# A change to a kernel

A Trainium2 kernel in Tile. Each change is traced through the code before it is run; then its result is given, and at the end why.

## The inputs

From the reference program:

~~~python
D_MODEL = 1024
BATCH = 1
SEQ = 512
DEPTH = 1
CHUNK = 64
Q_BLOCK = 128
TOKEN_BLOCK = 128
EPS = 1e-6
SB_HEADS = 8
SB_HEAD_DIM = 64
SB_WIDTH = SB_HEADS * SB_HEAD_DIM
MLA_HEADS = 8
MLA_NOPE_DIM = 64
MLA_ROPE_DIM = 32
MLA_QK_DIM = MLA_NOPE_DIM + MLA_ROPE_DIM
MLA_V_DIM = 64
MLA_Q_RANK = 384
MLA_KV_RANK = 256
MLA_WIDTH = MLA_HEADS * MLA_V_DIM
ROPE_THETA = 10000.0
MIX_WIDTH = SB_WIDTH + MLA_WIDTH
IN_SPLITS = (SB_WIDTH, 2 * SB_WIDTH, 3 * SB_WIDTH,
             3 * SB_WIDTH + MLA_Q_RANK,
             3 * SB_WIDTH + MLA_Q_RANK + MLA_KV_RANK)
IN_PROJ_WIDTH = 3 * SB_WIDTH + MLA_Q_RANK + MLA_KV_RANK + MLA_ROPE_DIM
PEER_HEADS = 8
PEER_N_KEYS = 128
PEER_N_EXPERTS = PEER_N_KEYS * PEER_N_KEYS
PEER_KEY_DIM = 256
PEER_HALF_DIM = PEER_KEY_DIM // 2
PEER_TOPK = 16
kernel_name = "hybrid_stickbreak_mla_peer_block"
_drawn_inputs = setup_inputs
def setup_inputs(seed: int = 0) -> dict:
    key = jax.random.key(seed)
    ks = jax.random.split(key, 20)
    f32 = jnp.float32
    def w(k_, shape, fan_in):
        return jax.random.normal(k_, shape, f32) * (fan_in ** -0.5)
    def gain(k_, shape):
        return 1.0 + 0.02 * jax.random.normal(k_, shape, f32)
    x = jax.random.normal(ks[0], (BATCH, SEQ, D_MODEL), f32)
    offset = jax.random.randint(ks[1], (BATCH, 1), 0, 1024, dtype=jnp.int32)
    positions = (offset + jnp.arange(SEQ, dtype=jnp.int32)[None, :]).astype(jnp.int32)
    return {
        "x": x,
        "positions": positions,
        "attn_norm": gain(ks[2], (DEPTH, D_MODEL)),
        "w_in": w(ks[3], (DEPTH, D_MODEL, IN_PROJ_WIDTH), D_MODEL),
        "cq_norm": gain(ks[4], (DEPTH, MLA_Q_RANK)),
        "w_uq": w(ks[5], (DEPTH, MLA_Q_RANK, MLA_HEADS * MLA_QK_DIM), MLA_Q_RANK),
        "ckv_norm": gain(ks[6], (DEPTH, MLA_KV_RANK)),
        "w_ukv": w(ks[7], (DEPTH, MLA_KV_RANK, MLA_HEADS * (MLA_NOPE_DIM + MLA_V_DIM)), MLA_KV_RANK),
        "q_norm": gain(ks[8], (DEPTH, MLA_QK_DIM)),
        "k_norm": gain(ks[9], (DEPTH, MLA_QK_DIM)),
        "sb_out_norm": gain(ks[10], (DEPTH, SB_WIDTH)),
        "mla_out_norm": gain(ks[11], (DEPTH, MLA_WIDTH)),
        "w_o": w(ks[12], (DEPTH, MIX_WIDTH, D_MODEL), MIX_WIDTH),
        "ffn_norm": gain(ks[13], (DEPTH, D_MODEL)),
        "peer_w_q": w(ks[14], (DEPTH, D_MODEL, PEER_HEADS * PEER_KEY_DIM), D_MODEL),
        "peer_sub_keys": w(ks[15], (DEPTH, 2, PEER_HEADS, PEER_N_KEYS, PEER_HALF_DIM), PEER_HALF_DIM),
        "peer_u": w(ks[16], (DEPTH, PEER_N_EXPERTS, D_MODEL), D_MODEL),
        "peer_v": w(ks[17], (DEPTH, PEER_N_EXPERTS, D_MODEL), D_MODEL),
    }
def setup_inputs(seed=0):
    import zlib
    import numpy as np
    out = dict(_drawn_inputs(seed))
    spreads = {}
    factors = {'attn_norm': 2.757,
     'cq_norm': 5.894,
     'ckv_norm': 3.828,
     'q_norm': 5.18,
     'k_norm': 5.21,
     'sb_out_norm': 5.402,
     'mla_out_norm': 5.436,
     'ffn_norm': 8.0,
     'peer_w_q': 5.32,
     'peer_sub_keys': 5.305,
     'peer_u': 5.844,
     'peer_v': 5.285}
    for name, (base, spread) in spreads.items():
        noise = np.random.default_rng([zlib.crc32(name.encode()), seed]).standard_normal(out[name].shape)
        drawn = base * np.exp(spread * noise) if base else spread * noise
        out[name] = __import__('jax').numpy.asarray(drawn.astype(out[name].dtype))
    for name, factor in factors.items():
        out[name] = (out[name] * factor).astype(out[name].dtype)
    return out
~~~

## The kernel

This version passes the check below. Parts that the changes do not touch are left out, as marked.

~~~python
import math
from contextlib import ExitStack
import numpy as np
import concourse.bacc as _bacc
import concourse.bass as bass
import concourse.tile as tile
from concourse import mybir
from concourse._compat import with_exitstack
from concourse.bass_utils import run_bass_kernel_spmd
F32 = mybir.dt.float32
F32R = mybir.dt.float32r
BF16 = mybir.dt.bfloat16
F16 = mybir.dt.float16
I32 = mybir.dt.int32
U32 = mybir.dt.uint32
AF = mybir.ActivationFunctionType
OP = mybir.AluOpType
AX = mybir.AxisListType
PS = bass.MemoryType.PSUM
P = 128
S = 512
D = 1024
KD = D // P
H = 8
NB = S // P
EPS = 1e-6
BIG = 1.0e30
NEG = -3.0e38
NKEY = 128
TOPK = 16
SLOTS = H * TOPK
TD = 384
GB = TD // P
GRP = 4
NG = NKEY // GRP
TB = 32
NTB = TD // TB
EQ = 8
LOC = {0: (0, 0), 1: (1, 0), 3: (1, 384), 2: (2, 0)}
BANKS = {"po": "o", "pl": "o", "pt": "t", "pm": "t", "y0": "x", "y1": "x", "y2": "x", "x0": "x", "x1": "x", "x2": "x"}
NBUF = {"o": 1, "t": 2, "x": 2}
CHUNKS = ((0, 512, (0,)), (1, 512, (1, 3)), (2, 256, (2,)))
LAG = 3
AHEAD = 100
GAHEAD = 300
MNB = 1
WB = 4
NW = 3
NR = 3
BEFORE = 76
STASH = 72
SCB = 4
EM0 = "ss0 lh0".split()
EM = "lm0 ss0 lh1 lo-1 sw0 lw0 so0".split()
ZB = 2
ORD0 = "x0 x1 x2 w1 x3 x4 x5 x6 x7 t".split()
ORD1 = "h0 wg0 l0 wg1 h1 wm0 l1 h2 wm1 l2 h3 l3 wh1 h4 wl1 l4 s0 h5 l5 s1 h6 l6 s2 h7 l7 s3 s4 s5 s6 s7".split()
WARM = 13
POOLQ = (1, 1)
POOLU = range(0, 32)
RATE = (0.5, 1.6, 1.05, 1.05, 0.5)
SEGS = ((0, 2, 16, 0), (2, 2, 8, 32), (4, 4, 4, 48), (8, 8, 2, 64))
NCAND = 80
GSCALE = 2.0 ** 15
QS = ((0, 5), (5, 8))
TWO_PI = 2.0 * math.pi
C1 = 6.28125
C2 = 0.0019350051879882812
C3 = TWO_PI - C1 - C2
MAGIC = 12582912.0
@with_exitstack
def hybrid_block(ctx: ExitStack, tc: tile.TileContext, A, out, out2, dbg=None, stop=None):
    nc = tc.nc
    dbg = dbg or {}
    def dump(name, ap):
        if name in dbg:
            nc.sync.dma_start(dbg[name], ap)
    def pool(stack, name, bufs=1, **kw):
        return stack.enter_context(tc.tile_pool(name=name, bufs=bufs, reuse_waits="tile", **kw))
    def copy_act(o, i, scale=1.0):
        return nc.scalar.activation(o, i, AF.Copy, scale=scale)
    keep = tc.keep_in_program_order
    def split(hi, lo, src, eng=None, fixed=False):
        a = copy_act(hi, src)
        if eng is nc.gpsimd:
            n = src.shape[-1] // 2
            for k in (slice(0, n), slice(n, 2 * n)):
                eng.tensor_sub(lo[:, k], src[:, k], hi[:, k].bitcast(F32))
            return
        b = nc.vector.tensor_sub(lo, src, hi.bitcast(F32))
        if fixed:
            keep(a)
            keep(b)
    def mm3(ps, wh, wl, xh, xl, start, stop):
        nc.tensor.matmul(ps, wh, xh, start=start, stop=False)
        nc.tensor.matmul(ps, wh, xl, start=False, stop=False)
        nc.tensor.matmul(ps, wl, xh, start=False, stop=stop)
    def wloader(ws, cap, nw=2, nr=3):
        def raw_load(src, n, name):
            raw = ws.tile([P, cap], F32, name=f"{name}_r", tag="wr", bufs=nr)[:, 0:n]
            nc.sync.dma_start(raw, src)
            return raw
        def wload(src, n, m, name, eng=None, fixed=False):
            with tc.high_priority(offset=AHEAD):
                return wload_(src, n, m, name, eng, fixed)
        def wload_(src, n, m, name, eng, fixed):
            return wsplit(raw_load(src, n * m, name), n, m, name, eng, fixed)
        def wparts(n, m, name):
            return [ws.tile([P, cap], F32R, name=f"{name}_{t}", tag=f"w{t}", bufs=nw)[:, 0:n * m] for t in "hl"]
        def wsplit(raw, n, m, name, eng=None, fixed=False):
            hi, lo = wparts(n, m, name)
            split(hi, lo, raw, eng, fixed)
            return wm3d((hi, lo), m)
        def wm3d(w, m):
            return [t.rearrange("p (n m) -> p n m", m=m) for t in w]
        return wload, raw_load, wparts, wm3d
    def ssum(acc, x, k):
        if k == 0:
            nc.gpsimd.tensor_copy(acc, x)
        else:
            nc.gpsimd.tensor_add(acc, acc, x)
    def rsqrt(pl, ps, n, tag, shape, into=None, fixed=False):
        v = pl.tile(shape, F32, name=f"rv_{tag}", tag=f"rv{shape[-1]}", bufs=1)
        nc.vector.tensor_scalar(v, ps, 1.0 / n, EPS, op0=OP.mult, op1=OP.add)
        r = (into or pl).tile(shape, F32, name=f"rr_{tag}", tag=f"rr_{tag}", bufs=1)
        a = nc.scalar.activation(r, v, AF.Ln)
        if fixed:
            keep(a)
        nc.scalar.activation(r, r, AF.Exp, scale=-0.5)
        nc.vector.scalar_tensor_tensor(v, v, -0.5, r, op0=OP.mult, op1=OP.mult)
        nc.vector.tensor_mul(v, v, r)
        nc.vector.scalar_tensor_tensor(r, v, 1.5, r, op0=OP.add, op1=OP.mult)
        return r
    cp = pool(ctx, "const")
    at = ctx.enter_context(ExitStack())
    ac = pool(at, "attc")
    def const(shape, dt, name, pl=ac):
        return pl.tile(shape, dt, name=name)
    gains = const([P, 31], F32, "gains", cp)
    g_attn, g_ffn = gains[:, 0:8], gains[:, 8:16]
    g_cq, g_ckv = gains[:, 16:19], gains[:, 19:21]
    g_sb, g_mla = gains[:, 21:25], gains[:, 25:29]
    g_q, g_k = gains[0:96, 29:30], gains[0:96, 30:31]
    ident = const([P, P], F32, "ident", cp)
    identb = const([P, P], BF16, "identb")
    ones = const([P, P], F32, "ones", cp)
    ntri = const([P, P], F32R, "ntri")
    causal = const([P, P], BF16, "causal")
    nones = const([P, P], F32R, "nones")
    nc.vector.memset(ones, 1.0)
    nc.gpsimd.affine_select(ident, ones, pattern=[[-1, P]], compare_op=OP.is_equal, fill=0.0,
                            base=0, channel_multiplier=1)
    def tables(tp, rows, posi):
        posf = tp.tile([P, NB], F32, name="posf")
        keep(nc.vector.tensor_copy(posf, posi))
        ang = tp.tile([P, NB, 16], F32, name="ang")
        rk = tp.tile([P, NB, 16], F32, name="rk")
        keep(nc.vector.tensor_mul(ang, posf[:, :, None].to_broadcast([P, NB, 16]),
                                  rows[:, None, 0:16].to_broadcast([P, NB, 16])))
        keep(nc.vector.tensor_scalar(rk, ang, 1.0 / TWO_PI, MAGIC, op0=OP.mult, op1=OP.add))
        keep(nc.vector.tensor_scalar(rk, rk, -MAGIC, None, op0=OP.add))
        for c in (C1, C2, C3):
            keep(nc.vector.scalar_tensor_tensor(ang, rk, -c, ang, op0=OP.mult, op1=OP.add))
        keep(nc.vector.tensor_scalar(ang, ang, math.pi, -math.pi, op0=OP.min, op1=OP.max))
        sin = tp.tile([P, NB, 16], F32, name="sin")
        cos = tp.tile([P, NB, 16], F32, name="cos")
        nsin = tp.tile([P, NB, 16], F32, name="nsin")
        hpi = tp.tile([P, 1], F32, name="hpi")
        nc.vector.memset(hpi, math.pi / 2)
        keep(nc.vector.scalar_tensor_tensor(cos, ang, -1.0, ang, op0=OP.mult, op1=OP.max))
        keep(nc.scalar.activation(sin, ang, AF.Sin))
        keep(nc.scalar.activation(cos, cos, AF.Sin, scale=-1.0, bias=hpi))
        def finish():
            keep(nc.scalar.preload_act_table_set("natural_log_exp_and_others"))
            products(tp, rows, sin, cos, nsin)
        return finish
    def products(tp, rows, sin, cos, nsin):
        nc.vector.tensor_scalar(nsin, sin, -1.0, None, op0=OP.mult)
        for tab, o in ((tabq, 16), (tabk, 48)):
            for half in range(2):
                hs = slice(16 * half, 16 * half + 16)
                g1 = rows[:, None, o + 16 * half:o + 16 * half + 16].to_broadcast([P, NB, 16])
                g2 = rows[:, None, o + 16 - 16 * half:o + 32 - 16 * half].to_broadcast([P, NB, 16])
                nc.vector.tensor_mul(tab[:, 0, :, hs], cos, g1)
                nc.vector.tensor_mul(tab[:, 1, :, hs], nsin if half == 0 else sin, g2)
        tri = tp.tile([P, P], F32, name="tri")
        nc.gpsimd.affine_select(tri, ones, pattern=[[-1, P]], compare_op=OP.is_ge, fill=0.0,
                                base=0, channel_multiplier=1)
        nc.vector.tensor_copy(identb, ident)
        nc.vector.tensor_scalar(ntri, tri, -1.0, None, op0=OP.mult)
        nc.vector.tensor_scalar(causal, tri, -BIG, None, op0=OP.mult)
        nc.vector.tensor_scalar(nones, ones, -1.0, None, op0=OP.mult)
    ap_ = pool(at, "stick")
    sbv = ap_.tile([P, NB, S], F32, name="sbv")
    sbq_h = ap_.tile([P, 4, S], F32R, name="sbq_h")
    sbq_l = ap_.tile([P, 4, S], F32R, name="sbq_l")
    sbk_h = ap_.tile([P, 4, S], F32R, name="sbk_h")
    sbk_l = ap_.tile([P, 4, S], F32R, name="sbk_l")
    def halves(h):
        par = h % 2
        return slice(64 * par, 64 * par + 64), slice(64 - 64 * par, 128 - 64 * par)
    la = at.enter_context(ExitStack())
    lp = pool(la, "latent")
    tabq = lp.tile([P, 2, NB, 32], F32, name="tabq")
    tabk = lp.tile([P, 2, NB, 32], F32, name="tabk")
    kp = lp.tile([P, NB, 32], F32, name="kp")
    kr = lp.tile([P, NB, 32], F32, name="kr")
    skp = lp.tile([P, NB], F32, name="skp")
# ... lines 209 to 211 left out
    with ExitStack() as pr:
        pp = pool(pr, "proj", side="right")
        ws = pool(pr, "wstream", side="right")
        wload, raw_load, wparts, wm3d = wloader(ws, KD * P)
        hh = pp.tile([P, KD, S], F32R, name="hh")
        hl = pp.tile([P, KD, S], F32R, name="hl")
        xs = [lp.tile([P, 4, S], F32, name=f"xs{j}", tag=f"xs{j}") for j in range(2)]
        xs = [xs[kk // 4][:, kk % 4] for kk in range(KD)]
        rows = pp.tile([P, 80], F32, name="rows")
        posi = pp.tile([P, NB], I32, name="posi")
        raws = {}
        with tc.high_priority(offset=5 * AHEAD):
            raws[0] = ws.tile([P, KD * P], F32, name="wm0_r", tag="wr", bufs=3)
            nc.scalar.dma_start(gains, A["gains"])
            for half in range(2):
                nc.scalar.dma_start(raws[0][:, 512 * half:512 * half + 512], A["wm"][0][:, 4 * half:4 * half + 4])
            for step in ORD0:
                if step == "t":
                    nc.sync.dma_start(posi, A["pos"])
                    nc.sync.dma_start(rows, A["rows"].to_broadcast([P, 80]))
                elif step[0] == "w":
                    raws[int(step[1])] = raw_load(A["wm"][int(step[1])], KD * P, f"wm{step[1]}")
                else:
                    nc.sync.dma_start(xs[int(step[1])], A["xT"][:, int(step[1])])
        psq = pz.tile([P, S], F32, name="psq", tag="z0")
        sqs = pp.tile([P, S], F32, name="sqs", tag="sqs", bufs=1)
        idle = pp.tile([P, S], BF16, name="idle")
        nc.gpsimd.memset(idle, 0.0)
        warm = pz.tile([P, S], F32, name="warm", tag="z2")
        for k in range(WARM):
            nc.tensor.matmul(warm, idle[:, 0:P], idle, start=True, stop=True)
        wm = {0: wparts(KD, P, "wm0")}
        for step in ORD1:
            what, k = step[:-1], int(step[-1])
            half = slice(512 * k, 512 * k + 512)
            if what == "h":
                keep(copy_act(hh[:, k], xs[k], scale=g_attn[:, k:k + 1]))
            elif what == "l":
                keep(nc.vector.scalar_tensor_tensor(hl[:, k], xs[k], g_attn[:, k:k + 1], hh[:, k].bitcast(F32),
                                                    op0=OP.mult, op1=OP.subtract))
            elif what == "wg":
                keep(copy_act(wm[0][0][:, half], raws[0][:, half]))
            elif what == "wm":
                keep(nc.vector.tensor_sub(wm[0][1][:, half], raws[0][:, half], wm[0][0][:, half].bitcast(F32)))
            elif what == "s":
                sq = pp.tile([P, S], F32, name="sq", tag="sq", bufs=2)
                keep(nc.scalar.activation(sq, xs[k], AF.Square))
                ssum(sqs, sq, k)
            elif what == "wh":
                wm[k] = wparts(KD, P, f"wm{k}")
                keep(copy_act(wm[k][0], raws[k]))
            else:
                keep(nc.vector.tensor_sub(wm[k][1], raws[k], wm[k][0].bitcast(F32)))
        wm = {k: wm3d(w, P) for k, w in wm.items()}
        def project(w, name):
            ps = pm.tile([P, S], F32, name=f"ps_{name}", tag="mm")
            for kk in range(KD):
                mm3(ps, w[0][:, kk], w[1][:, kk], hh[:, kk], hl[:, kk], kk == 0, kk == KD - 1)
            return ps
        def lowrank_raw(pss, name):
            n = len(pss)
            raw = pp.tile([P, n, S], F32, name=f"{name}_raw")
            sqs = pp.tile([P, S], F32, name=f"sqs{name}")
            for m in range(n):
                nc.vector.tensor_mul(raw[:, m], pss[m], rs)
                sq = pp.tile([P, S], F32, name="sq", tag="sq", bufs=2)
                nc.scalar.activation(sq, raw[:, m], AF.Square)
                ssum(sqs, sq, m)
            return raw, sqs
        def lowrank(raw, sqs, n, width, gain, name):
            pv = pz.tile([P, S], F32, name=f"{name}_v", tag="z2")
            nc.tensor.matmul(pv, ones, sqs, start=True, stop=True)
            r = rsqrt(pp, pv, width, name, [P, S])
            hi = lp.tile([P, n, S], F32R, name=f"{name}_h")
            lo = lp.tile([P, n, S], F32R, name=f"{name}_l")
            for m in range(n):
                nc.vector.scalar_tensor_tensor(raw[:, m], raw[:, m], gain[:, m:m + 1], r, op0=OP.mult, op1=OP.mult)
                split(hi[:, m], lo[:, m], raw[:, m])
            return hi, lo
        pss = [project(wm[m] if m in wm else wload(A["wm"][m], KD, P, f"wm{m}"), f"c{m}") for m in range(3)]
        tables(pp, rows, posi)()
        nc.tensor.matmul(psq, ones, sqs, start=True, stop=True)
        rs = rsqrt(pp, psq, D, "x", [P, S])
        cq = lowrank_raw(pss, "cq")
        pss = [project(wload(A["wm"][m], KD, P, f"wm{m}"), f"c{m}") for m in (3, 4)]
        ptr = pz.tile([P, S], F32, name="ptr", tag="z1")
        for b in range(NB):
            nc.tensor.transpose(ptr[:, b * P:(b + 1) * P], rs[:, b * P:(b + 1) * P], ident)
        rcol = pp.tile([P, NB], F32, name="rcol")
        nc.vector.tensor_copy(rcol, ptr[:, ::P])
        ckv = lowrank_raw(pss, "ckv")
        with ExitStack() as wv_:
            vp = pool(wv_, "wv", bufs=4)
            for j in range(2):
                js = slice(272 * j, 272 * j + 272)
                pv = [pm.tile([P, 272], F32, name=f"pv{b}{j}", tag="mm") for b in range(NB)]
                for kk in range(KD):
                    wvh = vp.tile([P, 272], F32R, name=f"wvh{j}{kk}", tag="wvh")
                    wvl = vp.tile([P, 272], F32R, name=f"wvl{j}{kk}", tag="wvl")
                    split(wvh, wvl, raw_load(A["wv"][:, kk, js], 272, f"wv{j}{kk}"))
                    st, sp = kk == 0, kk == KD - 1
                    if (j, kk) == (0, 1):
# ... lines 314 to 321 left out
                for b in range(NB):
                    if j == 0:
                        copy_act(sbv[:, b, 0:272], pv[b], scale=rcol[:, b:b + 1])
                    else:
                        copy_act(sbv[:, b, 272:512], pv[b][:, 0:240], scale=rcol[:, b:b + 1])
                        copy_act(kp[:, b], pv[b][:, 240:272], scale=rcol[:, b:b + 1])
        dump("sbv", sbv)
        w2 = la.enter_context(ExitStack())
        w2p = pool(w2, "w2")
        wqh = w2p.tile([P, 3, 768], F32R, name="wqh")
        wql = w2p.tile([P, 3, 768], F32R, name="wql")
        wkh = lp.tile([P, 2, 1024], F32R, name="wkh", tag="xs0")
        wkl = lp.tile([P, 2, 1024], F32R, name="wkl", tag="xs1")
        for m in range(8):
            ps = project(wload(A["wqk"][m], KD, P, f"wqk{m}"), f"qk{m}")
            t = pp.tile([P, S], F32, name="qkt", tag="qkt", bufs=2)
            if m % 2 == 0:
                nc.vector.scalar_tensor_tensor(t, ps, 0.125, rs, op0=OP.mult, op1=OP.mult)
                split(sbq_h[:, m // 2], sbq_l[:, m // 2], t)
            else:
                nc.vector.tensor_mul(t, ps, rs)
                split(sbk_h[:, m // 2], sbk_l[:, m // 2], t)
            if m < 3:
                split(wqh[:, m], wql[:, m], raw_load(A["wuq"][:, m], 768, f"wuq{m}"))
            elif m < 5:
                split(wkh[:, m - 3], wkl[:, m - 3], raw_load(A["wukv"][:, m - 3], 1024, f"wukv{m}"))
    om = ctx.enter_context(ExitStack())
    op_ = pool(om, "mixed", side="right")
    mixh = [op_.tile([P, 4, S], F32R, name=f"mixh{j}") for j in range(2)]
    mixl = [op_.tile([P, 4, S], F32R, name=f"mixl{j}") for j in range(2)]
    osq = [op_.tile([P, S], F32, name=f"osq{j}") for j in range(2)]
    rs_ = [None, None]
    wo, pairs = {}, {}
    def mixed(j, m, fixed=False):
        pt = pairs[j]
        hi, lo, gm = mixh[j][:, m], mixl[j][:, m], (g_sb, g_mla)[j][:, m:m + 1]
        a = copy_act(hi, pt, scale=gm)
        b = nc.vector.scalar_tensor_tensor(lo, pt, gm, hi.bitcast(F32), op0=OP.mult, op1=OP.subtract)
        if fixed:
            keep(a)
            keep(b)
    ml = at.enter_context(ExitStack())
    mp = pool(ml, "heads", side="right")
    qn = mp.tile([P, NB, H, 96], F32, name="qn")
    kn = mp.tile([P, NB, H, 96], F32, name="kn")
    vm = mp.tile([P, NB, H, 64], F32, name="vm")
    def rotate(pl, dst, src, tab, shape, nm, eng=nc.vector):
        u = pl.tile(shape, F32, name=f"ru{nm}", tag=f"ru{len(shape)}", bufs=2)
        w = pl.tile(shape, F32, name=f"rw{nm}", tag=f"rw{len(shape)}", bufs=2)
        half = shape[:-1] + [16]
        eng.tensor_mul(w[..., 0:16], src[..., 16:32], tab[1][..., 0:16].to_broadcast(half))
        eng.tensor_mul(w[..., 16:32], src[..., 0:16], tab[1][..., 16:32].to_broadcast(half))
        eng.tensor_mul(u, src, tab[0].to_broadcast(shape))
        eng.tensor_add(dst, u, w)
    def mmz(z, o, lhsT, rhs, start=False):
        nc.tensor.matmul(z[:, o:o + rhs.shape[-1]], lhsT, rhs, start=start, stop=False, skip_group_check=True)
    st_, stacks = {}, {}
    def stack_tiles(pl, k):
        t = [pl.tile([P, S], F32R, name=f"{nm}{k}") for nm in ("k2", "q2", "q0")]
        nc.gpsimd.memset(t[2][halves(k + 1)[0]].bitcast(F32), 0.0)
        return t
    def stack(h, t):
        own, other = halves(h)
        m = h // 2
        for k, rows, src in ((0, own, sbk_h), (0, other, sbk_l), (1, own, sbq_h), (1, other, sbq_h), (2, own, sbq_l)):
            nc.sync.dma_start(t[k][rows].bitcast(F32), src[own, m].bitcast(F32))
        stacks[h] = t
    def stick_scores(h, pl, tp):
        k2, q2, q0 = stacks.pop(h)
        z = [pz.tile([P, S], F32, name=f"z{h}{c}", tag=f"z{c}") for c in range(3)]
        sh, sl = {}, {}
        for c, cn, sbs in CHUNKS:
            for sb in sbs:
# ... lines 395 to 397 left out
                mmz(z[c], o, k2[:, ks], q0[:, t0:])
                mmz(z[c], o, identb, causal)
            w = tp.tile([P, S], F32, name=f"w{h}{c}", tag="w", bufs=WB if h else 1)[:, 0:cn]
            sh[c] = pl.tile([P, cn], F32R, name=f"sh{h}{c}", tag=f"sh{c}", bufs=1)
            sl[c] = pl.tile([P, cn], F32R, name=f"sl{h}{c}", tag=f"sl{c}", bufs=1)
# ... lines 403 to 405 left out
            nc.vector.scalar_tensor_tensor(w, z[c][:, 0:cn], 0.0, w, op0=OP.max, op1=OP.add)
            split(sh[c], sl[c], w)
        st_[h] = (z, sh, sl)
    early = pool(ml, "early", side="right")
    stk = [stack_tiles(early, 0)]
    stack(0, stk[0])
    with ExitStack() as pr:
        pp = pool(pr, "headt", side="right")
        sq = pp.tile([P, NB, 32], F32, name="sqp")
        nc.scalar.activation(sq, kp, AF.Square)
        nc.vector.reduce_sum(skp, sq, axis=AX.X)
        rotate(pp, kr, kp, (tabk[:, 0], tabk[:, 1]), [P, NB, 32], "k")
        for b in range(NB):
            if b == ZB and "ss0" in EM0:
                stick_scores(0, early, early)
            bs = slice(b * P, (b + 1) * P)
            pq = [pm.tile([P, 96 * (h1 - h0)], F32, name=f"pq{b}{h0}", tag="mm") for h0, h1 in QS]
            for m in range(3):
                for j, (h0, h1) in enumerate(QS):
                    js = slice(96 * h0, 96 * h1)
                    nc.tensor.matmul(pq[j], cq[0][:, m, bs], wqh[:, m, js], start=(m == 0), stop=False)
                    nc.tensor.matmul(pq[j], cq[1][:, m, bs], wqh[:, m, js], start=False, stop=False)
                    nc.tensor.matmul(pq[j], cq[0][:, m, bs], wql[:, m, js], start=False, stop=(m == 2))
            pk = [pm.tile([P, S], F32, name=f"pk{b}{j}", tag="mm") for j in range(2)]
# ... lines 430 to 435 left out
            sq = pp.tile([P, H, 96], F32, name="sqq", tag="sqq", bufs=2)
            for j, (h0, h1) in enumerate(QS):
                nc.scalar.activation(sq[:, h0:h1], pq[j].rearrange("p (h d) -> p h d", d=96), AF.Square)
            sk = pp.tile([P, H, 64], F32, name="sqk", tag="sqk", bufs=2)
            pkk = pk[0].rearrange("p (h d) -> p h d", d=64)
            nc.scalar.activation(sk, pkk, AF.Square)
            ss = pp.tile([P, 2 * H], F32, name="ss", tag="ss", bufs=2)
            nc.vector.reduce_sum(ss[:, 0:H], sq, axis=AX.X)
            nc.vector.reduce_sum(ss[:, H:], sk, axis=AX.X)
            nc.vector.tensor_scalar(ss[:, H:], ss[:, H:], skp[:, b:b + 1], None, op0=OP.add)
            r = rsqrt(pp, ss, 96, f"qk{b}", [P, 2 * H])
            last = b == NB - 1
            eng = nc.vector if last else nc.gpsimd
            for j, (h0, h1) in enumerate(QS):
                nc.vector.tensor_mul(qn[:, b, h0:h1], pq[j].rearrange("p (h d) -> p h d", d=96),
                                     r[:, h0:h1, None].to_broadcast([P, h1 - h0, 96]))
            rotate(pp, qn[:, b, :, 64:96], qn[:, b, :, 64:96], (tabq[:, 0, b, None], tabq[:, 1, b, None]),
                   [P, H, 32], f"q{b}", eng)
            nc.vector.tensor_mul(kn[:, b, :, 0:64], pkk, r[:, H:, None].to_broadcast([P, H, 64]))
            eng.tensor_mul(kn[:, b, :, 64:96], kr[:, b, None, :].to_broadcast([P, H, 32]),
                           r[:, H:, None].to_broadcast([P, H, 32]))
            copy_act(vm[:, b], pk[1].rearrange("p (h d) -> p h d", d=64))
    la.close()
    pj.close()
    with ExitStack() as aa:
        tp = pool(aa, "att_t", bufs=2)
        pa = pool(aa, "pa", bufs=1, space=PS)
        ax = pool(aa, "att_x")
        aug = ax.tile([104, S], F32, name="aug")
        augk = tp.tile([P, S], F32, name="augk", tag="w", bufs=WB)
        nc.sync.dma_start(aug[96:104], A["aug"][:, 0])
        nc.sync.dma_start(augk[96:104], A["aug"][:, 1])
        qa = [ax.tile([104, S], F32R, name=f"qa{k}") for k in range(2)]
        ka = [ax.tile([104, S], F32R, name=f"ka{k}") for k in range(2)]
        mxp = [ax.tile([P, 104], F32, name=f"mxp{k}") for k in range(2)]
        for k in range(2):
            nc.gpsimd.memset(mxp[k][:, 0:96], 0.0)
            nc.gpsimd.memset(mxp[k][:, 96:100], 1.0)
            nc.vector.tensor_copy(qa[k][96:104], aug[96:104])
            nc.vector.tensor_copy(ka[k][96:104], augk[96:104])
        stk.append(stack_tiles(ax, 1))
        stack(1, stk[1])
        def bank(nm, shape=None):
            tag = BANKS[nm[:2]]
            return pa.tile(shape or [P, S], F32, name=nm, tag=tag, bufs=NBUF[tag])
        def stick_weights(h):
            z, sh, sl = st_[h]
            a = {}
            for c, cn, sbs in CHUNKS:
                for part in (sh, sl):
                    mmz(z[c], 0, ntri, part[c])
                for sb in sbs:
                    for jb in range(sb + 1, NB):
                        cj, o = LOC[jb]
                        for part in (sh, sl):
                            mmz(z[c], LOC[sb][1] + (jb - sb) * P, nones, part[cj][:, o:o + (NB - jb) * P])
                a[c] = tp.tile([P, cn], F32, name=f"a{h}{c}", tag=f"a{c}")
                nc.scalar.activation(a[c], z[c][:, 0:cn], AF.Exp)
            st_[h] = a
        def stick_out(h):
            hs, a = slice(h * 64, (h + 1) * 64), st_.pop(h)
            own, other = halves(h)
            if h % 2 == 0:
                pl = op_ if h == H - 2 else tp
                pairs[0] = pl.tile([P, S], F32, name=f"pair0{h}", tag="pair0", bufs=1)
            o = pairs[0][own]
            po = bank(f"po{h}")
            for sb, rows in ((0, other), (1, own), (2, own), (3, other)):
                c, k = LOC[sb]
                nc.tensor.matmul(po[rows, sb * P:], sbv[:, sb, hs], a[c][:, k:k + (NB - sb) * P],
                                 start=(sb < 2), stop=(sb >= 2), skip_group_check=True)
            copy_act(o, po[other])
            nc.vector.tensor_add(o[:, P:], o[:, P:], po[own, P:])
            pair_done(0, h)
        def pair_done(j, h):
            if h % 2 == 0:
                return
            if h < H - 1:
                mixed(j, h // 2)
            if h == 1:
                nc.scalar.activation(osq[j], pairs[j], AF.Square)
            else:
                sq = tp.tile([P, S], F32, name=f"sq{j}{h}", tag=f"sq{j}", bufs=1)
                nc.scalar.activation(sq, pairs[j], AF.Square)
                nc.gpsimd.tensor_add(osq[j], osq[j], sq)
        lt = {}
        def latent_heads(h):
            parts = []
            for nm, src, g, hi in (("q", qn, g_q, qa[h % 2]), ("k", kn, g_k, ka[h % 2])):
                pt = bank(f"pt{nm}{h}")
                for b in range(NB):
                    nc.tensor.transpose(pt[0:96, b * P:(b + 1) * P], src[:, b, h, :], ident)
                lo = tp.tile([96, S], F32R, name=f"{nm}l{h}", tag=f"{nm}l")
                copy_act(hi[0:96], pt[0:96], scale=g)
                nc.vector.scalar_tensor_tensor(lo, pt[0:96], g, hi[0:96].bitcast(F32), op0=OP.mult, op1=OP.subtract)
                parts += [hi, lo]
            lt[h] = parts
        def latent_max(h):
# ... lines 534 to 543 left out
            pt = bank(f"pm{h}")
            nc.tensor.transpose(pt[0:104, 0:P], mx, ident)
            nc.vector.tensor_mul(qh[96:104].rearrange("r (c t) -> r c t", c=NB),
                                 aug[96:104].rearrange("r (c t) -> r c t", c=NB),
                                 pt[96:104, None, 0:P].to_broadcast([8, NB, P]))
        def latent_weights(h):
            qh, ql, kh, kl = lt[h]
            p = {}
            for c, cn, sbs in CHUNKS:
# ... lines 553 to 559 left out
                p[c] = tp.tile([P, cn], F32, name=f"p{h}{c}", tag=f"p{c}")
                nc.scalar.activation(p[c], x[:, 0:cn], AF.Exp, scale=96 ** -0.5)
            lt[h] = p
        def latent_out(h):
            p = lt.pop(h)
            own, other = halves(h)
            if h % 2 == 0:
                pl = op_ if h == H - 2 else tp
                pairs[1] = pl.tile([P, S], F32, name=f"pair1{h}", tag="pair1", bufs=1)
            po = bank(f"pl{h}")
            for sb in range(NB):
                c, k = LOC[sb]
                for rows, w in ((own, vm[:, sb, h]), (other, ones[:, 0:64])):
                    nc.tensor.matmul(po[rows, sb * P:], w, p[c][:, k:k + (NB - sb) * P],
                                     start=(sb == 0), stop=(sb == NB - 1), skip_group_check=True)
            if h % 2 == 0:
                pairs[2] = tp.tile([P, S], F32, name=f"r{h}", tag="r", bufs=1)
            copy_act(pairs[1][own], po[own])
            nc.vector.tensor_copy(pairs[2][own], po[other])
            if h % 2:
# ... lines 580 to 582 left out
        def scores_and_next(h):
            stick_scores(h, tp if h % 2 else early, tp)
            if h + 1 < H:
                stack(h + 1, stk[(h + 1) % 2])
        STEPS = {"lh": latent_heads, "lm": latent_max, "lw": latent_weights, "lo": latent_out,
                 "ss": scores_and_next, "sw": stick_weights, "so": stick_out}
        for step in EM0:
            if step != "ss0":
                STEPS[step[:2]](int(step[2:]))
        for h in range(H):
            for step in EM:
                k = h + int(step[2:])
                if 0 <= k < H and f"{step[:2]}{k}" not in EM0:
                    STEPS[step[:2]](k)
        latent_out(H - 1)
    at.close()
# ... lines 599 to 602 left out
    dp = ctx.enter_context(tc.tile_pool(name="scratch", bufs=1, space=bass.MemoryType.DRAM))
    gd = dp.tile([NG, P, NTB, GRP, TB], F32, name="gd")
    pd = dp.tile([NG, P, GRP, TD], F32, name="pd")
    rp = pool(ctx, "resid")
    x2 = rp.tile([P, KD, S], F32, name="x2")
    acc = rp.tile([P, D], F32, name="acc")
# ... lines 609 to 612 left out
    h2n = np_.tile([P, D], F32, name="h2n")
    pe_ = ctx.enter_context(ExitStack())
    hp = pool(pe_, "hid")
    h2h = hp.tile([P, KD, S], F32R, name="h2h")
    h2l = hp.tile([P, KD, S], F32R, name="h2l")
# ... lines 618 to 620 left out
    eh = ep.tile([P, KD, S], F32R, name="eh")
    el = ep.tile([P, KD, S], F32R, name="el")
    def scales():
        for j in range(2):
            ps = pm.tile([P, S], F32, name=f"ptr{j}", tag="sc")
            nc.tensor.matmul(ps, ones, osq[j], start=True, stop=True)
            rs_[j] = rsqrt(xp, ps, 512, f"mix{j}", [P, S], fixed=True)
    pv = pm.tile([P, S], F32, name="pv2", tag="sc")
    sqs = xp.tile([P, S], F32, name="sqs2", tag="sqs", bufs=1)
    pso = {}
    def project(dc, j):
        if j == 0:
            if dc not in wo:
                wo[dc] = wload(A["wo"][dc], KD, P, f"wo{dc}")
        ps = pso[dc, j] = pm.tile([P, S], F32, name=f"pso{dc}{j}", tag="mm", bufs=4)
        for kk in range(4):
            mm3(ps, wo[dc][0][:, 4 * j + kk], wo[dc][1][:, 4 * j + kk], mixh[j][:, kk], mixl[j][:, kk],
                kk == 0, kk == 3)
# ... lines 639 to 645 left out
    for dc in range(KD):
# ... lines 647 to 649 left out
        x = xp.tile([P, S], F32, name="xr", tag="xr", bufs=2)
        nc.sync.dma_start(x, A["xT"][:, dc])
        t = [xp.tile([P, S], F32, name=f"pn{j}", tag=f"pn{j}", bufs=2) for j in range(2)]
        nc.vector.tensor_mul(t[0], pso.pop((dc, 0)), rs_[0])
        nc.gpsimd.tensor_add(t[0], t[0], x)
        nc.vector.tensor_mul(t[1], pso.pop((dc, 1)), rs_[1])
        nc.vector.tensor_add(x2[:, dc], t[0], t[1])
        xg = xp.tile([P, S], F32, name="xg2", tag="xg", bufs=2)
        nc.vector.tensor_scalar(xg, x2[:, dc], g_ffn[:, dc:dc + 1], None, op0=OP.mult)
        split(eh[:, dc], el[:, dc], xg)
        sq = xp.tile([P, S], F32, name="sq2", tag="sq", bufs=2)
        nc.scalar.activation(sq, x2[:, dc], AF.Square)
        if dc < KD - 1:
            ssum(sqs, sq, dc)
    nc.tensor.matmul(pv, ones, sqs, start=True, stop=False)
    nc.tensor.matmul(pv, ones, sq, start=False, stop=True)
    r2 = rsqrt(xp, pv, D, "h2", [P, S], hp)
    def query(h, c, hi, lo):
        w = wload(A["wq"][2 * h + c], KD, P, f"wq{h}{c}", nc.gpsimd if POOLQ[c] and h else None)
        ps = pm.tile([P, S], F32, name=f"psx{h}{c}", tag="mm", bufs=4)
        for kk in range(KD):
            mm3(ps, w[0][:, kk], w[1][:, kk], hi[:, kk], lo[:, kk], kk == 0, kk == KD - 1)
        return ps
    early_q = [query(0, c, eh, el) for c in range(2)]
    for half in range(2):
        pt = [pm.tile([P, 4, P], F32, name=f"ptn{half}{j}", tag="g") for j in range(2)]
        for q in range(4):
            dc = 4 * half + q
            t = xp.tile([P, S], F32, name="h2r", tag="h2r", bufs=5)
            nc.vector.scalar_tensor_tensor(t, x2[:, dc], g_ffn[:, dc:dc + 1], r2, op0=OP.mult, op1=OP.mult)
            split(h2h[:, dc], h2l[:, dc], t)
            nc.tensor.transpose(pt[0][:, q], t[:, TD:], ident)
            nc.tensor.transpose(pt[1][:, q], x2[:, dc, TD:], ident)
        hs = slice(512 * half, 512 * half + 512)
        copy_act(h2n[:, hs], pt[0].rearrange("p a b -> p (a b)"))
        copy_act(acc[:, hs], pt[1].rearrange("p a b -> p (a b)"))
    dump("x2", x2)
    ee.close()
    mx_.close()
# ... lines 689 to 691 left out
    eidx = gp.tile([P, SLOTS], I32, name="eidx")
    coef = gp.tile([P, SLOTS], F32, name="coef")
    pre = gp.tile([P, SLOTS], F32, name="pre")
    gate = gp.tile([P, SLOTS], F32, name="gate")
    ready = [0]
    def gathers():
        rows = []
        def fetch(table, s, use):
            row = gp.tile([P, D], F32, name=f"row_{s}", tag="row", bufs=LAG + 2)
            tc.keep_in_program_order(nc.gpsimd.indirect_dma_start(
                out=row, out_offset=None, in_=table,
                in_offset=bass.IndirectOffsetOnAxis(ap=eidx[:, s:s + 1], axis=0)))
            rows.append((use, row, s))
        def use_u(row, s):
            tc.keep_in_program_order(nc.vector.tensor_tensor_reduce(row, row, h2n, 1.0, 0.0, OP.mult, OP.add,
                                                                    pre[:, s:s + 1]))
            if s % TOPK == TOPK - 1:
                hs = slice(s - TOPK + 1, s + 1)
                nc.scalar.activation(coef[:, hs], pre[:, hs], AF.Gelu)
                nc.vector.tensor_mul(coef[:, hs], coef[:, hs], gate[:, hs])
        def use_v(row, s):
            tc.keep_in_program_order(nc.vector.scalar_tensor_tensor(acc, row, coef[:, s:s + 1], acc,
                                                                    op0=OP.mult, op1=OP.add))
        for table, use in ((A["u"], use_u), (A["v"], use_v)):
            for s in range(SLOTS):
# ... lines 717 to 728 left out
    def gath(n, after=None):
        owed[0] += n
        if owed[0] < 1.0:
            return
        if after is not None:
            tok = gp.tile([1, 1], F32, name="tok", tag="tok", bufs=4)
            tc.keep_in_program_order(nc.gpsimd.tensor_copy(tok, after[0:1, 0:1].bitcast(F32)))
        while owed[0] >= 1.0:
            owed[0] -= 1.0
            if not next(gen, False):
                return
    kept = {}
    def keep_group(pl, g, **kw):
        t = pl.tile([P, GRP, TD], F32, name=f"kept{g}", **kw)
        kept.update({g * GRP + m: t[:, m] for m in range(GRP)})
# ... lines 744 to 749 left out
    ioti = sp_.tile([P, P], I32, name="ioti")
    nc.gpsimd.iota(ioti, pattern=[[1, P]], base=0, channel_multiplier=0)
    iota = sp_.tile([P, 64, 2], F16, name="iota")
    nc.vector.tensor_copy(iota, ioti.rearrange("p (a b) -> p a b", b=2))
    iom = sp_.tile([P, TOPK, TOPK], BF16, name="iom")
    nc.vector.tensor_copy(iom, ioti[:, 0:TOPK, None].to_broadcast([P, TOPK, TOPK]))
    bi = sp_.tile([P, NB, H, TOPK], F32, name="bi")
    bj = sp_.tile([P, NB, H, TOPK], F32, name="bj")
    bg = sp_.tile([P, NB, H, TOPK], F32, name="bg")
    def first(i):
        g, m = i // GRP, i % GRP
        w = wload(A["ut"][i], KD, P, f"u{i}", nc.gpsimd if i in POOLU else None)
        ps = pm.tile([P, TD], F32, name=f"psu{i}", tag="mm", bufs=4)
# ... lines 763 to 768 left out
        else:
            if m == 0:
                first.buf = pp_.tile([P, GRP, TD], F32, name=f"p{i}", tag="p", bufs=2)
# ... lines 772 to 779 left out
    def more(n, k=0):
        first.rate = k
        for _ in range(round(2 * n)):
            next(steps, None)
    def top16(v, ix, s, width, nm):
        s2 = sp_.tile([P, width], F32, name=f"s2{nm}", tag=f"s2{width}", bufs=2)
        nc.vector.max(v[:, 0:8], s)
        nc.vector.max_index(ix[:, 0:8], v[:, 0:8], s)
        nc.vector.match_replace(s2, v[:, 0:8], s, NEG)
        nc.vector.max(v[:, 8:16], s2)
        nc.vector.max_index(ix[:, 8:16], v[:, 8:16], s2)
    rt_ = sel_.enter_context(ExitStack())
    sp_ = pool(rt_, "route", side="right")
    def queries(h):
        skr = sp_.tile([P, 2 * P], F32, name=f"skr{h}", tag="skr", bufs=2)
        nc.sync.dma_start(skr, A["sk"][:, 2 * h:2 * h + 2, :])
        skh = sp_.tile([P, 2, P], F32R, name=f"skh{h}", tag="skh", bufs=2)
        skl = sp_.tile([P, 2, P], F32R, name=f"skl{h}", tag="skl", bufs=2)
        split(skh, skl, skr.rearrange("p (c n) -> p c n", c=2))
        both = []
        for c in range(2):
            if h:
                q = query(h, c, h2h, h2l)
            else:
                q = sp_.tile([P, S], F32, name=f"tq{c}", tag="tq", bufs=1)
                nc.vector.tensor_mul(q, early_q[c], r2)
            qh = sp_.tile([P, S], F32R, name=f"qh{h}{c}", tag="qh", bufs=2)
            ql = sp_.tile([P, S], F32R, name=f"ql{h}{c}", tag="ql", bufs=2)
# ... lines 808 to 810 left out
    def scores(h, parts):
        both = []
        for c, (qh, ql, kh, kl) in enumerate(parts):
            pc = pm.tile([P, NB, P], F32, name=f"pc{h}{c}", tag="sc")
# ... lines 815 to 819 left out
            sc = sp_.tile([P, NB, P], F32, name=f"sc{h}{c}", tag="sc", bufs=SCB)
# ... lines 821 to 824 left out
    for h in range(H):
# ... lines 826 to 830 left out
        tv = sp_.tile([P, 2, NB, TOPK], F32, name=f"tv{h}", tag="tv", bufs=2)
        ti = sp_.tile([P, 2, NB, TOPK], U32, name=f"ti{h}", tag="ti", bufs=2)
# ... lines 833 to 835 left out
        ca = sp_.tile([P, NB, NCAND], F32, name=f"ca{h}", tag="ca", bufs=2)
# ... lines 837 to 841 left out
        bv = sp_.tile([P, NB, TOPK], F32, name=f"bv{h}", tag="bv", bufs=2)
        bp = sp_.tile([P, NB, TOPK], I32, name=f"bp{h}", tag="bp", bufs=2)
        for b in range(NB):
            top16(bv[:, b], bp[:, b].bitcast(U32), ca[:, b], NCAND, f"{h}{b}")
        w_, u_, a_, t_ = [sp_.tile([P, NB, TOPK], I32, name=f"dec{k}{h}", tag=f"dec{k}", bufs=1) for k in range(4)]
# ... lines 847 to 853 left out
        ab = sp_.tile([P, 2, NB, TOPK], BF16, name=f"ab{h}", tag="ab", bufs=2)
        copy_act(ab[:, 0], a_)
        copy_act(ab[:, 1], t_)
        ti2 = sp_.tile([P, 2, NB * TOPK, 2], BF16, name=f"ti2{h}", tag="ti2", bufs=2)
        copy_act(ti2, ti.rearrange("p c t k -> p c (t k)")[:, :, :, None].to_broadcast([P, 2, NB * TOPK, 2]))
        for c, dst in ((0, bi), (1, bj)):
            full = [P, NB, TOPK, TOPK]
            eq = sp_.tile(full, BF16, name=f"eq{h}{c}", tag="eq", bufs=2)
# ... lines 862 to 866 left out
        d = sp_.tile([P, NB, TOPK], F32, name=f"d{h}", tag="dd", bufs=2)
        nc.vector.tensor_sub(d, bv, bv[:, :, 0:1].to_broadcast([P, NB, TOPK]))
        nc.scalar.activation(d, d, AF.Exp)
        sm = sp_.tile([P, NB], F32, name=f"sm{h}", tag="sm", bufs=2)
# ... lines 871 to 883 left out
    for b in range(GB):
        pt = pm.tile([P, 4, P], F32, name=f"pt{b}", tag="sc")
# ... lines 886 to 888 left out
        iT = sp_.tile(two, F16, name=f"iT{b}", tag="iT", bufs=2)
        jT = sp_.tile(two, F16, name=f"jT{b}", tag="jT", bufs=2)
        nc.vector.tensor_copy(iT, pt[:, 0, :, None].to_broadcast(two))
        nc.vector.tensor_copy(jT, pt[:, 1, :, None].to_broadcast(two))
        gT = [sp_.tile(two, F16, name=f"gT{b}{k}", tag=f"gT{k}", bufs=2) for k in range(2)]
        res = sp_.tile([P, P], F32, name=f"res{b}", tag="res", bufs=2)
# ... lines 895 to 897 left out
        for q in range(P // TB):
            gbuf = sp_.tile([P, NKEY, TB], F32, name=f"gbuf{b}{q}", tag="gbuf", bufs=2)
            for e in range(TB // EQ):
                t0 = q * TB + e * EQ
                full = [P, EQ, 64, 2]
                def per_token(a):
                    return a[:, t0:t0 + EQ, None, :].to_broadcast(full)
                def tokens(nm):
                    return sp_.tile(full, F16, name=f"{nm}{b}{t0}", tag=nm, bufs=2)
# ... lines 907 to 915 left out
                for t4 in range(EQ // 4):
                    pg = pm.tile([P, 4, P], F32, name=f"pg{b}{t0}{t4}", tag="g")
# ... lines 918 to 934 left out
    gr0 = kp_.tile([P, NTB, GRP, TB], F32, name="gr0")
# ... lines 936 to 946 left out
    pacc = [[pm.tile([P, S], F32, name=f"pacc{b}{j}") for j in range(2)] for b in range(GB)]
# ... lines 948 to 952 left out
    for n, i in enumerate(order):
        g, m = i // GRP, i % GRP
        if m == 0:
            if i < stash:
                pr = kp_.tile([P, GRP, TD], F32, name=f"pr{g}", **ring)
# ... lines 958 to 960 left out
            if n:
                gr = cp_.tile([P, NTB, GRP, TB], F32, name=f"gr{g}", tag="gr", bufs=3)
# ... lines 963 to 965 left out
        if n:
            cv = c.rearrange("p (b t) -> p b t", t=TB)
            keep(nc.vector.tensor_mul(cv, cv, gr[:, :, m]))
            ch = cp_.tile([P, TD], F32R, name=f"ch{i}", tag="ch", bufs=3)
            cl = cp_.tile([P, TD], F32R, name=f"cl{i}", tag="cl", bufs=3)
# ... lines 971 to 974 left out
        wh, wl = [t.rearrange("p n m -> p (n m)") for t in w]
# ... lines 976 to 985 left out
    for b in range(GB):
        for j in range(2):
            o = cp_.tile([P, S], F32, name=f"o{b}{j}", tag="gr", bufs=3)
            (copy_act if j else nc.vector.tensor_copy)(o, pacc[b][j])
            nc.sync.dma_start(out[b, :, S * j:S * j + S], o)
def lay(i):
    f = np.float32
    def c(a):
        return np.ascontiguousarray(a)
    def col(g):
        return g.reshape(-1, P).T
    def tiles(m):
        K, N = m.shape
        return c(m.reshape(K // P, P, N // P, P).transpose(2, 1, 0, 3))
    def kmajor(m):
        return c(m.reshape(-1, P, m.shape[1]).transpose(1, 0, 2))
    R = {}
    R["xT"] = c(i["x"][0].T.reshape(KD, P, S).transpose(1, 0, 2))
    R["pos"] = c(i["positions"].reshape(NB, P).T)
    half, own = (np.arange(S) % P < 64), np.arange(S) // P == np.arange(NB)[:, None]
# ... lines 1006 to 1020 left out
    R["wm"] = tiles(w[:, 1536:2176])
# ... lines 1022 to 1034 left out
def kernel(**inputs):
    arrays = lay({k: np.asarray(v) for k, v in inputs.items()})
    nc = _bacc.Bacc("TRN2", target_bir_lowering=False, num_devices=1)
    A = {n: nc.dram_tensor(n, a.shape, mybir.dt.from_np(a.dtype), kind="ExternalInput").ap() for n, a in arrays.items()}
    out = nc.dram_tensor("out_0_dram", (GB, P, D), F32, kind="ExternalOutput").ap()
    out2 = nc.dram_tensor("out_1_dram", (S - TD, D), F32, kind="ExternalOutput").ap()
# ... lines 1041 to 1048 left out
~~~

## The check

Each version is built for the chip and then run in the instruction-level simulator with its race detector on. The run must end, and the outputs must be finite and agree with the reference within bounds. A version can fail by a data race, a semaphore race, a deadlock, NaN or inf, wrong values, a read of memory that it has not written, or a refusal by the build. The simulator fills memory that was never written with NaN and refuses most reads of bytes that still belong to an earlier tile. Tile gives a tile its slot at its first write; tiles of one tag take their slots in the order in which the code first writes them, while other ready work may be reordered; a deadlock over slots is found when the kernel is built.

## Change 1, to the kernel above

~~~diff
--- before.py
+++ after.py
@@ -53,8 +53,8 @@
 EM0 = "ss0 lh0".split()
 EM = "lm0 ss0 lh1 lo-1 sw0 lw0 so0".split()
 ZB = 2
-ORD0 = "x0 x1 x2 w1 x3 x4 x5 x6 x7 t".split()
-ORD1 = "h0 wg0 l0 wg1 h1 wm0 l1 h2 wm1 l2 h3 l3 wh1 h4 wl1 l4 s0 h5 l5 s1 h6 l6 s2 h7 l7 s3 s4 s5 s6 s7".split()
+ORD0 = "x0 a b x1 x2 w1 x3 x4 x5 w2 x6 x7 t".split()
+ORD1 = "h0 wg0 l0 wg1 wm0 h1 wm1 l1 h2 l2 wh1 wl1 h3 l3 h4 l4 h5 l5 h6 l6 s0 h7 l7 s1 wh2 wl2 s2 s3 s4 s5 s6 s7".split()
 WARM = 13
 POOLQ = (1, 1)
 POOLU = range(0, 32)
@@ -150,6 +150,12 @@
     nc.vector.memset(ones, 1.0)
     nc.gpsimd.affine_select(ident, ones, pattern=[[-1, P]], compare_op=OP.is_equal, fill=0.0,
                             base=0, channel_multiplier=1)
+    tri = const([P, P], F32, "tri")
+    nc.gpsimd.affine_select(tri, ones, pattern=[[-1, P]], compare_op=OP.is_ge, fill=0.0, base=0, channel_multiplier=1)
+    keep(nc.vector.tensor_scalar(nones, ones, -1.0, None, op0=OP.mult))
+    keep(nc.vector.tensor_copy(identb, ident))
+    keep(nc.vector.tensor_scalar(ntri, tri, -1.0, None, op0=OP.mult))
+    keep(nc.vector.tensor_scalar(causal, tri, -BIG, None, op0=OP.mult))
     def tables(tp, rows, posi):
         posf = tp.tile([P, NB], F32, name="posf")
         keep(nc.vector.tensor_copy(posf, posi))
@@ -183,13 +189,6 @@
                 g2 = rows[:, None, o + 16 - 16 * half:o + 32 - 16 * half].to_broadcast([P, NB, 16])
                 nc.vector.tensor_mul(tab[:, 0, :, hs], cos, g1)
                 nc.vector.tensor_mul(tab[:, 1, :, hs], nsin if half == 0 else sin, g2)
-        tri = tp.tile([P, P], F32, name="tri")
-        nc.gpsimd.affine_select(tri, ones, pattern=[[-1, P]], compare_op=OP.is_ge, fill=0.0,
-                                base=0, channel_multiplier=1)
-        nc.vector.tensor_copy(identb, ident)
-        nc.vector.tensor_scalar(ntri, tri, -1.0, None, op0=OP.mult)
-        nc.vector.tensor_scalar(causal, tri, -BIG, None, op0=OP.mult)
-        nc.vector.tensor_scalar(nones, ones, -1.0, None, op0=OP.mult)
     ap_ = pool(at, "stick")
     sbv = ap_.tile([P, NB, S], F32, name="sbv")
     sbq_h = ap_.tile([P, 4, S], F32R, name="sbq_h")
@@ -223,12 +222,14 @@
         with tc.high_priority(offset=5 * AHEAD):
             raws[0] = ws.tile([P, KD * P], F32, name="wm0_r", tag="wr", bufs=3)
             nc.scalar.dma_start(gains, A["gains"])
-            for half in range(2):
-                nc.scalar.dma_start(raws[0][:, 512 * half:512 * half + 512], A["wm"][0][:, 4 * half:4 * half + 4])
+            keep(copy_act(pp.tile([P, 1], F32, name="tab"), ones[:, 0:1]))
             for step in ORD0:
                 if step == "t":
                     nc.sync.dma_start(posi, A["pos"])
                     nc.sync.dma_start(rows, A["rows"].to_broadcast([P, 80]))
+                elif step in "ab":
+                    half = "ab".index(step)
+                    nc.sync.dma_start(raws[0][:, 512 * half:512 * half + 512], A["wm"][0][:, 4 * half:4 * half + 4])
                 elif step[0] == "w":
                     raws[int(step[1])] = raw_load(A["wm"][int(step[1])], KD * P, f"wm{step[1]}")
                 else:
~~~

### Trace

1. The diff, hunk by hunk.
 - `ORD0` gains `a`, `b` and `w2`. `ORD1` is reordered and gains `wh2 wl2`. This touches tags `wr` (3 slots), `wh` and `wl` (2 slots each).
 - `tri` becomes a tile of `ac`, [128,128] F32. `nones`, `identb`, `ntri` and `causal` are written early on VectorE under `keep`.
 - The same writes leave `products`, with the old `tri` of pool `proj`.
 - The two `wm[0]` loads move from the scalar queue to the sync queue as steps `a` and `b`. A one-column ACT copy into a new tile `tab` is added.

2. `ORD0` parsing. For `x0`, `step == "t"` is false, `"x0" in "ab"` is false, `step[0] == "w"` is false, so x0 loads. For `a`, half is 0 and columns 0:512 are filled from k tiles 0..3. For `b`, half is 1, columns 512:1024, k tiles 4..7. Both lie inside the 1024-column `raws[0]`. `w1` and `w2` call `raw_load` for matrices 1 and 2. `t` still loads `posi` and `rows`. All x0..x7 occur once. Every input tile therefore has a writer.

3. Tag `wr`. First writes come in the order raws[0] (at `a`), raws[1] (`w1`), raws[2] (`w2`): three tiles in three slots. The next user is matrix 3, through `wload`, which needs raws[0] back. Its readers are `wg0 wg1 wm0 wm1`, all early in `ORD1`. That closes without a wait on later work.

4. `ORD1` by hand. `h0` writes hh[0] from x0. `wg0` fills the first half of wm0's high part from raws[0][0:512], `l0` reads hh[0], `wg1` fills the second half, `wm0` and `wm1` parse as `what="wm"` with halves 0 and 1 and read the high halves already written. A middle trip: `wh1` runs `wparts` and `copy_act(wm[1][0], raws[1])`, and `wl1` subtracts. Each `l` for k=0..7 follows its `h`, and each k appears once. `s0` to `s7` appear in order, so `ssum` with k=0 copies first. `wh2` sets `wm[2]` before `wl2` reads it. In the comprehension over `range(3)`, `m in wm` is now true for all three, so no second load of matrix 2 is made.

5. Does the third `wparts` stall for ever? Tags `wh` and `wl` have `nw=2`. wm0 and wm1 hold both slots when `wh2` is to be written, and wm0's readers are the matmuls of `project(wm[0])`, traced after `wh2`. So `wh2` must wait on instructions that stand later in the code.
 - Those matmuls need wm0 (wg0, wg1, wm0, wm1) and hh/hl for kk=0..7. In `ORD1` the last of these are `h7 l7`, before `wh2 wl2`. Neither wm2 nor any `s` step is among the operands.
 - They run on TensorE and are not under `keep`; they are ready work that can go ahead of the blocked ACT write. Their PSUM tile `ps_c0` is the first projection tile of tag `mm` in this block, so nothing produced by wm2 has to leave first.
 - Held behind `wh2` on ACT are s2..s7 and the kept table operations of ACT; behind `wl2` on VectorE are its kept table operations. `psq` depends on sqs, but `project(0)` does not depend on `psq`.
 The chain is h/l/wm0 → project 0 → release of wm0 → wh2/wl2 → project 2. No edge leads back, so it is acyclic. The price is a stall of ACT and VectorE, not a hang.

6. Could wm2 overwrite wm0 while the array still reads it? The release depends on all accessors, including the later-traced matmuls, so the wait covers the last of the 24 matmuls of project 0. Matrix 3 then takes wm1's slot after project 1, and first-write order wm0, wm1, wm2, wm3 is that of the code. Other operands of project 1 and 2 remain in their own slots.

7. `sq` under the reordered squares: tag `sq` has 2 slots, each freed by the GpSimd `ssum`, which waits on nothing from ACT beyond its own square. With `s0`, `s1` before `wh2` and `s2` after, both slots drain on GpSimd meanwhile. Nothing waits in a ring here.

8. The early constants. `ones` is set by VectorE memset; both `affine_select` calls read it on GpSimd. `ntri` and `causal` read `tri`, `identb` reads `ident`, `nones` reads `ones`: each source is traced before its reader and the cross-engine waits come from Tile. The kept VectorE chain waits on GpSimd, which at that point waits only on the memset. Operands are all SBUF, so the Trainium skill's ban on GpSimd touching PSUM is not in play. Values are unchanged: -1 on the triangle, -1e30 in bf16, -1 everywhere. Their readers, `mmz` with `identb`, `causal`, `ntri` and `nones`, come in the stick phase. `products` keeps only the table work, and no remaining line there names `tri`.

9. The `tab` copy. It reads `ones[:, 0:1]`, written by the memset, and writes one F32 column nobody reads. `gains` and `raws[0]` are not involved. The Trainium skill lists copy among the filler functions of every table set, so the later `Sin` and `preload_act_table_set` order stays valid.

10. Queue move. `a` and `b` now share the sync queue with x loads and w loads. Completion order on one queue is not given by issue order, according to the Trainium skill, but every reader here gets its own wait from Tile and the two halves are disjoint bytes.

11. Space. In `proj`, 512 bytes go and `tab` comes; the `ac` gain of 512 lasts through attention. Printed attention tiles, bytes per partition: cp 1,148; ac 2,048 with `tri`; stick 40,960; mixed 36,864 plus pairs 4,096; heads 32,768; early 18,432 (6,144 + 10,240 + 2,048); att_t 57,344 (w 8,192, a 10,240, sh/sl 10,240, pairs 4,096, sq 4,096, ql/kl 8,192, p 10,240, r 2,048); att_x 17,216. The sum is 210,876 of about 212,800, so about 1,900 remain; about 2,400 remained before. Tiles in the left-out lines of latent_max, stick_scores and latent_out are not known. Only an unseen total between about 1,900 and about 2,400 bytes would turn the fit into a refusal. A narrow window, left open.

12. Weighing. No certain fault was found. The riskiest new access is `keep(copy_act(wm[k][0], raws[k]))` at `wh2`, a third tile in a two-slot tag, written before the first tile's readers are traced; it closes because `h7 l7` stand before `wh2` in `ORD1`, and the project-0 matmuls need nothing after them. A build refusal over slots or space is the remaining small risk. The forecast is a pass.

Verdict before the run: it passes the check (chance of passing: 85 in 100).

### Result

The version passed the check. It also gave the right result on a Trainium2 chip.

## Why change 1 passed

A near version deadlocked:

~~~text
DeadlockException: Deadlock detected!
Tile wm2_h_170 (needed by I-172, InstActivation from kernel.py::81) is waiting for a slot of tag 'wh' of pool 'wstream' (bufs=2); all of that tag's slots are held by wm0_h_148, wm1_h_160.
Tile wv00_r_417 (needed by I-418, InstDMACopy from kernel.py::101) is waiting for a slot of tag 'wr' of pool 'wstream' (bufs=3); all of that tag's slots are held by wm2_r_124, wm3_r_329, wm4_r_360.
If the tiles on a line above must be live at the same time, raise bufs= for their tag or give some of them another tag.
  line 1042, in kernel: with tile.TileContext(nc) as tc:
~~~

From that version to this one:

~~~diff
--- before.py
+++ after.py
@@ -55,5 +55,5 @@
 ZB = 2
 ORD0 = "x0 a b x1 x2 w1 x3 x4 x5 w2 x6 x7 t".split()
-ORD1 = "h0 wg0 l0 wg1 wm0 h1 wm1 l1 h2 l2 wh1 wl1 h3 l3 h4 l4 h5 l5 wh2 h6 l6 wl2 h7 l7 s0 s1 s2 s3 s4 s5 s6 s7".split()
+ORD1 = "h0 wg0 l0 wg1 wm0 h1 wm1 l1 h2 l2 wh1 wl1 h3 l3 h4 l4 h5 l5 h6 l6 s0 h7 l7 s1 wh2 wl2 s2 s3 s4 s5 s6 s7".split()
 WARM = 13
 POOLQ = (1, 1)
~~~

The easiest place to break was `wh2` in `ORD1`. Tag `wh` has two slots (`nw=2`), held by wm0 and wm1, so wm2's high tile waits for the project-0 matmuls that read wm0. Those matmuls run `for kk in range(KD)` and so need every `hh` and `hl` slice up to k=7. The writers are placed by `keep(copy_act(hh[:, k], ...))` and its VectorE partner, which fix program order. `ORD1` writes `h7 l7` before `wh2 wl2`, so the chain runs one way, and only s2 to s7 of the list stand behind it.

The near version has `wh2 h6 l6 wl2 h7 l7`. There h6 and h7 are held in order behind `wh2` on ACT, `wh2` needs project 0 to finish, and project 0 needs h6 and h7. The message names that wait: `wm2_h_170`, an InstActivation, for tag `wh`, held by `wm0_h_148` and `wm1_h_160`. Its second line, `wv00_r_417` on tag `wr`, is likely a consequence, since `wm2_r_124` is freed only after `wh2` and `wl2` read it.

The deciding rule, that a tile gets its slot at its first write and a third tile waits for a release, comes from the check's text and the message; the order of the steps comes from the code.

The trace in hindsight. The forecast was right. Step 5 decided it: it followed `wh2` to wm0's release, listed what project 0 needs, and closed on `h7 l7` standing earlier. The numbers recount: 8 k tiles times 3 matmuls give 24, and step 11's printed tiles sum to 210,876 bytes, leaving about 1,900 of about 212,800. Step 11 left its space doubt open because it rested on left-out lines of latent_max, stick_scores and latent_out; the accepted build settles that the kernel fits. The stall that step 5 gives as the price is likely but its length is not shown by any run.

To carry over. When a write kept in program order needs a third tile of a two-slot tag, list every operand of the readers that free the slot it waits for, and check that each producer of those operands, direct or indirect, that is kept on that write's engine stands before that write.
